# A change to a kernel

A Trainium2 kernel in raw Bass for eight cores. Each change is traced through the code before it is run; then its result is given, and at the end why.

## The inputs

From the reference program:

~~~python
D_MODEL = 1024
BATCH = 8
SEQ = 4096
DEPTH = 2
DEC_BATCH = 8
DEC_SEQ = 32
PAST_LEN = 4096
CHUNK = 64
N_EVEN = (DEPTH + 1) // 2
N_ODD = DEPTH // 2
POOL_GROUPS = 4
POOL_WINDOWS = (2, 4, 8, 16)
POOL_WIDTH = D_MODEL // 2
POOL_GROUP_DIM = POOL_WIDTH // POOL_GROUPS
POOL_HIST = max(POOL_WINDOWS) - 1
ATT_WIDTH = D_MODEL // 2
ATT_HEADS = 8
ATT_HEAD_DIM = ATT_WIDTH // ATT_HEADS
LEFT_CHUNKS = 8
BAND = LEFT_CHUNKS * CHUNK
REL_CLIP = 128
ML_WIDTH = D_MODEL
ML_HEADS = 4
ML_HEAD_DIM = ML_WIDTH // ML_HEADS
EVEN_IN = 2 * POOL_WIDTH + 4 * ATT_WIDTH
ODD_IN = 5 * ML_WIDTH + 2 * ML_HEADS
RMS_EPS = 1e-6
LN_EPS = 1e-6
def setup_inputs(seed: int = 0) -> dict:
    key = jax.random.key(seed)
    ks = jax.random.split(key, 20)
    nrm = jax.random.normal
    f32 = jnp.float32
    cache_rows = min(BAND, PAST_LEN)
    b_i = 0.1 * nrm(ks[16], (N_ODD, ML_HEADS), f32)
    b_f = jnp.linspace(3.0, 6.0, ML_HEADS, dtype=f32)[None, :] + 0.1 * nrm(ks[17], (N_ODD, ML_HEADS), f32)
    return {
        "x_prompt": nrm(ks[0], (BATCH, SEQ, D_MODEL), f32),
        "x_sample": nrm(ks[1], (DEC_BATCH, DEC_SEQ, D_MODEL), f32),
        "cache_pool": nrm(ks[2], (N_EVEN, DEC_BATCH, POOL_HIST, POOL_WIDTH), f32),
        "cache_k": nrm(ks[3], (N_EVEN, DEC_BATCH, cache_rows, ATT_HEADS, ATT_HEAD_DIM), f32),
        "cache_v": nrm(ks[4], (N_EVEN, DEC_BATCH, cache_rows, ATT_HEADS, ATT_HEAD_DIM), f32),
        "state_C": 0.05 * nrm(ks[5], (N_ODD, DEC_BATCH, ML_HEADS, ML_HEAD_DIM, ML_HEAD_DIM), f32),
        "state_n": 0.5 * jnp.abs(nrm(ks[6], (N_ODD, DEC_BATCH, ML_HEADS, ML_HEAD_DIM), f32)),
        "state_m": nrm(ks[7], (N_ODD, DEC_BATCH, ML_HEADS), f32),
        "norm_pre": 1.0 + 0.05 * nrm(ks[8], (DEPTH, D_MODEL), f32),
        "norm_post": 1.0 + 0.05 * nrm(ks[9], (DEPTH, D_MODEL), f32),
        "w_in_even": nrm(ks[10], (N_EVEN, D_MODEL, EVEN_IN), f32) * D_MODEL ** -0.5,
        "w_pool_mix": nrm(ks[11], (N_EVEN, POOL_GROUPS, POOL_GROUP_DIM, POOL_GROUP_DIM), f32) * POOL_GROUP_DIM ** -0.5,
        "pool_scale": 1.0 + 0.1 * nrm(ks[12], (N_EVEN, POOL_WIDTH), f32),
        "rel_bias": 0.5 * nrm(ks[13], (N_EVEN, ATT_HEADS, 2 * REL_CLIP + 1), f32),
        "w_out_even": nrm(ks[14], (N_EVEN, POOL_WIDTH + ATT_WIDTH, D_MODEL), f32) * (POOL_WIDTH + ATT_WIDTH) ** -0.5,
        "w_in_odd": nrm(ks[15], (N_ODD, D_MODEL, ODD_IN), f32) * D_MODEL ** -0.5,
        "b_gate_odd": jnp.concatenate([b_i, b_f], axis=-1),
        "mlstm_norm": 1.0 + 0.05 * nrm(ks[18], (N_ODD, ML_WIDTH), f32),
        "w_out_odd": nrm(ks[19], (N_ODD, ML_WIDTH, D_MODEL), f32) * ML_WIDTH ** -0.5,
    }
~~~

## The kernel

This version passes the check below. Parts that the changes do not touch are left out, as marked.

~~~python
import numpy as np
from contextlib import ExitStack
import concourse.bass as bass
import concourse.mybir as mybir
from concourse.bass_utils import run_bass_kernel_spmd
F32 = mybir.dt.float32
BF16 = mybir.dt.bfloat16
ALU = mybir.AluOpType
AF = mybir.ActivationFunctionType
AX = mybir.AxisListType
D = 1024
T = 4096
NS = 32
NMT = 8
NCH = 32
POOLW = (2, 4, 8, 16)
EPS = 1e-6
class Sig:
    def __init__(self, nc, stack, name, marks, by=1):
        self.name = name
        self.sem = stack.enter_context(nc.semaphore("s_" + name))
        self.marks = marks
        self.by = by
        self.n = 0
        self.layer = 0
# ... lines 26 to 30 left out
    def tick(self, *key):
        self.n += self.by
        self.marks[self.flat(key)] = self.n
        return self.sem, self.by
    def at(self, *key):
        if "second" not in self.marks:
            return self.sem, 1
        return self.sem, self.marks[self.flat(key)]
    def now(self):
        return self.sem, self.n
# ... lines 41 to 44 left out
    def wait_ge(self, sem, value):
        if self.met.get(sem.name, 0) < value:
            self.met[sem.name] = value
            self.e.wait_ge(sem, value)
class Banks:
    def __init__(self, marks, ring, layer=0):
        self.marks = marks
        self.layer = layer
        self.size = ring
        self.area = {}
        self.before = {}
        self.held = {}
        self.n = 0
    def fill(self, key, *areas):
        self.before[key] = [self.held[a] for a in areas if a in self.held]
        for a in areas:
            self.held[a] = key
        self.area[key] = areas
    def ring(self, key):
# ... lines 64 to 76 stand in the diff
    "a_sq", "a_h", "a_bank", "a_tanh", "a_exp", "a_e4", "a_post", "a_kT", "a_m", "a_C", "a_hc", "a_ctr",
    "v_const", "v_e4", "v_hT", "v_V", "v_gate", "v_pool", "v_mix", "v_PT", "v_nrm", "v_att", "v_y",
    "v_m", "v_wv", "v_S", "v_st", "v_C", "v_out", "v_oT", "v_sg",
# ... lines 80 to 86 stand in the diff
W0_COL = {"u": 0, "q": 512, "k": 1024, "V": 1536, "gp": 2048, "ga": 2560}
GROUPS = (((0, 0, 4),), ((-1, 0, 4),), ((-2, 0, 3), (3, 3, 4)), ((-3, 0, 2), (2, 2, 4)), ((-4, 0, 1), (1, 1, 4)))
# ... lines 89 to 93 left out
def l0_order(banks):
    order = []
# ... lines 96 to 98 left out
    def after(n, *s):
        later.append([n, s])
# ... lines 101 to 106 left out
    def dense(item):
        kind = item[0]
        if kind == "call":
            order.extend(s for s in item[1:] if s[0] != "ld" or s[1] < 4 * NMT)
            return
        banks.ring(item)
        order.append(item)
# ... lines 114 to 121 stand in the diff
        return {"hT": 0.45, "mix": 0.25, "call": 0.0, "pool_p": 0.2}.get(item[0], 1.73)
    def in_proj(m):
        items = []
        for j in range(4):
            items.append(("V", m, j))
# ... lines 127 to 154 stand in the diff
                items.append(("out", g, 1))
# ... lines 156 to 164 stand in the diff
        step("sq", g)
        step("h", g)
        step("ld", g + 2)
    for g in (2, 3):
        step("sq", g)
    pending = []
    for r in range(-1, NMT):
        items = round_items(r)
        groups = groups_of(r) if r >= 0 else []
        total = sum(cost(i) for i in items)
        done = 0.0
        spread = len(groups) if r + 1 < NMT else 8
# ... lines 177 to 191 stand in the diff
            dense(items.pop(0))
    while pending:
        pv(banks, order, *pending.pop(0))
    for item in round_items(NMT):
        dense(item)
    while later:
        passed()
    sample_order(banks, order)
    return order
def pv(banks, order, m, hp, j):
    if j == 0:
        banks.fill(("nd", m, hp), "nd")
    order.append(("pv", m, hp, j))
    if j == 4:
        order.append(("norm", m, hp))
def sample_order(banks, order):
# ... lines 208 to 210 left out
    for blk in range(4):
        banks.ring(("kTc", blk))
        order.append(("kTc", blk))
    banks.ring(("s_cpool",))
    order.append(("s_cpool",))
    for kind in ("u", "q", "k", "gp", "ga"):
# ... lines 217 to 222 stand in the diff
    banks.ring(("s_mix",))
    order.append(("s_mix",))
    for hp in range(4):
        banks.fill(("S", "s", hp, 0), "S")
        banks.fill(("nd", "s", hp), "nd")
        order.append(("s_att", hp))
# ... lines 229 to 235 stand in the diff
def rows_of(c):
    return NS if c == "s" else 128
# ... lines 238 to 241 left out
def l1_order(banks):
    order = []
# ... lines 244 to 250 left out
    def after(n, s):
        later.append([n, s])
    def put(s):
        kind = s[0]
        if kind in ("hT", "kT", "outT", "ctr", "cin"):
            banks.ring(s)
        elif kind in ("q", "gate", "k", "v", "o", "z", "out") and s not in banks.area:
            lead(s)
        elif kind in ("S", "gT"):
# ... lines 260 to 265 left out
        if kind in ("q", "gate", "k", "v", "o", "z", "out"):
# ... lines 267 to 287 left out
    def dense(c):
        r = tile_of(c)
        new = tile_chunks(r)[0] == c
        items = [("gate", r)] if new else []
        items += [("k", c, 0), ("k", c, 1), ("o", c, 0), ("z", c, 0), ("o", c, 1), ("z", c, 1), ("v", c, 0), ("v", c, 1)]
        if new:
            items += [("q", r, fc) for fc in range(8)]
        return items
# ... lines 296 to 376 left out
def build_nc(marks):
    nc = bass.Bass("TRN2", target_bir_lowering=False)
    def din(name, shape):
        return nc.dram_tensor(name, shape, F32, kind="ExternalInput").ap()
    def dout(name, shape):
        return nc.dram_tensor(name, shape, F32, kind="ExternalOutput").ap()
# ... lines 383 to 390 left out
    gpre = din("gpre", [128, 2, 8])
    gpost = din("gpost", [128, 2, D])
# ... lines 393 to 395 left out
    pscale = din("pscale", [128, 4])
# ... lines 397 to 399 left out
    corr = din("corr", [128, 4, 16])
    ident = din("ident", [128, 128])
# ... lines 402 to 420 left out
    x1d = nc.dram_tensor("x1d", [T, D], F32, kind="Internal").ap()
    x1sd = nc.dram_tensor("x1sd", [NS, D], F32, kind="Internal").ap()
    with ExitStack() as st:
        S = {n: Sig(nc, st, n, marks) for n in SIGNALS}
# ... lines 425 to 432 left out
        with ExitStack() as st0:
            def sb0(name, shape, dt=F32):
                return st0.enter_context(nc.sbuf_tensor(name, shape, dt))
# ... lines 436 to 438 left out
            E4 = sb0("E4", [128, 8, 4, 128], BF16)
            kR = sb0("kR", [128, 4, 12, 128], BF16)
            Vr = sb0("Vr", [128, 12, 512], BF16)
            qT = sb0("qT", [128, 2, 4, 512], BF16)
            xr = sb0("xr", [128, 2, D])
            h = sb0("h", [128, 2, D], BF16)
# ... lines 445 to 451 stand in the diff
            mixedT = sb0("mixedT", [128, 9, 512], BF16)
            ex = sb0("ex", [128, 3, 2, 512], BF16)
            tg = sb0("tg", [128, 2, 512])
            rr = sb0("rr", [128, 512])
            ysb = sb0("ysb", [128, D])
            xq = sb0("xq", [128, 2, D])
            junk = sb0("junk", [128, D], BF16)
            identf = sb0("identf", [128, 128])
            identb = sb0("identb", [128, 128], BF16)
            gpre_t = sb0("gpre_t", [128, 2, 8])
            gpost_t = sb0("gpost_t", [128, D])
            wmixb = sb0("wmixb", [128, 4, 128], BF16)
            pscale_t = sb0("pscale_t", [128, 4])
            corr_t = sb0("corr_t", [128, 4, 16])
            twos = sb0("twos", [128, 64], BF16)
            nhalf = sb0("nhalf", [128, 1])
            nb = sb0("nb", [128, 8, 2])
# ... lines 469 to 471 left out
            prs = sb0("prs", [128, 2, 2])
            ostg = tA[:, :, 0:512]
            biasf = xq[:].rearrange("p a (h d q) -> p (a h) d q", d=2, q=128)
            maskf = ysb[:, 0:256].rearrange("p (d q) -> p d q", d=2)
            hTs = tg[:, 0, 0:128].bitcast(BF16).rearrange("p (k t) -> p k t", k=8)
            uTs = tg[:, 0, 128:320].rearrange("p (g t) -> p g t", g=4)
            qTs = tg[:, 0, 320:384].bitcast(BF16).rearrange("p (g t) -> p g t", g=4)
            kTs = tg[:, 0, 384:448].bitcast(BF16).rearrange("p (g t) -> p g t", g=4)
            tgs = tg[:, 1, 0:256].rearrange("p (k g t) -> p k g t", k=2, g=4)
# ... lines 481 to 488 left out
            B = Banks(marks, 4)
            order = l0_order(B)
            gs_all = [(m, hp, j) for m in range(NMT) for hp, j in groups_of(m)]
            ex_slot = {k: n % 3 for n, k in enumerate(gs_all)}
            ex_prev = {k: gs_all[n - 3] if n >= 3 else None for n, k in enumerate(gs_all)}
            def bank(key):
# ... lines 495 to 500 stand in the diff
                q = Seq(e)
                def need_free(key):
                    for sv in B.free(key, S):
                        q.wait_ge(*sv)
                def transposes(key, src, n, nt, done):
# ... lines 506 to 509 left out
                    i.then_inc(*S[done].tick(key))
# ... lines 511 to 529 left out
                for s in order:
# ... lines 531 to 587 left out
                    elif kind == "out" and s[1] != "s":
                        g, hf = s[1:]
# ... lines 590 to 654 left out
            def act0(e):
                q = Seq(e)
                def from_bank(key, out, src):
                    q.wait_ge(*S["pe_bank"].at(key))
                    e.copy(out=out, in_=src).then_inc(*S["a_bank"].tick(key))
                    B.emptied(key, S["a_bank"], *key)
                def square_out(key, nt, par):
                    q.wait_ge(*S["pe_out"].at(key))
                    q.wait_ge(*S["a_sq"].now())
# ... lines 664 to 675 stand in the diff
                        q.wait_ge(*S["a_sq"].now())
                        q.wait_ge(*S["a_post"].now())
                        e.activation(out=junk[:], in_=xr[:, g % 2, :], func=AF.Square, scale=1.0 / 32.0, accum_out=ms[:, g:g + 1]).then_inc(*S["a_sq"].tick(g))
                    elif kind == "h":
                        g = s[1]
                        q.wait_ge(*S["g_rs"].at(g))
                        if g >= 2:
                            q.wait_ge(*S["pe_hT"].at("hT", g - 2))
                        e.activation(out=h[:, g % 2, :], in_=xr[:, g % 2, :], func=AF.Copy, scale=rs[:, g:g + 1]).then_inc(*S["a_h"].tick(g))
# ... lines 685 to 742 left out
                    elif kind == "kTc":
                        q.wait_ge(*S["pe_hT"].at(s))
                        src = bank(s).bitcast(BF16).rearrange("p (k t) -> p k t", k=8)[:, 0:4, :]
# ... lines 746 to 749 left out
                    elif kind == "s_feat":
                        src = bank(s)[:, 0:4 * NS].rearrange("p (c t) -> p c t", c=4)
# ... lines 752 to 764 left out
                    elif kind == "s_att":
# ... lines 766 to 770 left out
                        e.activation(out=ex[0:NS, hp % 2, :, 4 * NS:5 * NS], in_=pS[0:NS, :, 4 * NS:5 * NS], func=AF.Exp,
                                     scale=0.125).then_inc(*S["a_exp"].tick("s", hp))
# ... lines 773 to 778 left out
            def tanh_before(s, n):
                return tanhs[tanh_at[s] - n] if tanh_at[s] >= n else None
# ... lines 781 to 787 stand in the diff
                        q.wait_ge(*S["pe_bank"].at("mix", NMT - 1, 3))
                    elif m:
                        q.wait_ge(*S["pe_bank"].at("mix", m - 1, 3))
                    if m == NMT - 1:
                        q.wait_ge(*S["d_o0"].at("v", 3))
                        q.wait_ge(*S["d_o1"].at("k", 3))
# ... lines 794 to 821 stand in the diff
                    q.wait_ge(*S["v_nrm"].now())
                    e.tensor_tensor(out=r, in0=r, in1=gate, op=ALU.mult).then_inc(*S["v_nrm"].tick("rg", m, hp))
                    q.wait_ge(*S["v_nrm"].now())
                    if m == "s" and hp == 0:
                        q.wait_ge(*S["pe_out"].at("out", 4 * NMT - 1, 1))
                    elif m != "s" and m:
# ... lines 828 to 853 stand in the diff
                    if s[0] == "gp":
                        if m:
# ... lines 856 to 864 stand in the diff
                def hT_out(key, out, nt, *ev):
                    q.wait_ge(*S["pe_hT"].at(key))
                    src = bank(key).bitcast(BF16).rearrange("p (k t) -> p k t", k=8)[:, :, 0:nt]
                    e.tensor_tensor(out=out, in0=src, in1=gpre_t[:, 0, :].unsqueeze(2).to_broadcast([128, 8, nt]), op=ALU.mult).then_inc(*S["v_hT"].tick(*ev))
                    B.emptied(key, S["v_hT"], *ev)
# ... lines 870 to 877 stand in the diff
                        q.wait_ge(*S["v_e4"].now())
                    if kind == "hT":
                        g = s[1]
                        hT_out(s, hT[:, :, (g % 4) * 128:(g % 4 + 1) * 128], 128, g)
                    elif kind == "V":
# ... lines 883 to 886 left out
                        e.tensor_copy(out=Vr[:, (4 * m + j) % 12, :], in_=bank(s)).then_inc(*S["v_V"].tick(s))
                        if m < NMT - 1:
# ... lines 889 to 896 stand in the diff
                        q.wait_ge(*S["pe_bank"].at(key))
                        q.wait_ge(*S["v_gate"].at("gp", m, 3))
                        if m:
                            q.wait_ge(*S["pe_out"].at("out", 4 * m - 1, 1))
                        e.scalar_tensor_tensor(out=mixedT[:, g, :], in0=bank(key), scalar=pscale_t[:, g:g + 1], in1=gpT[:, g, :], op0=ALU.mult,
                                               op1=ALU.mult).then_inc(*S["v_mix"].tick(m, g))
                        B.emptied(key, S["v_mix"], m, g)
                    elif kind == "qk":
# ... lines 905 to 911 left out
                        else:
                            i0, i1, d0 = TABLED[j]
                            lo = max(i0, parts(m, j)[0][1])
                            x = ex[:, b, :, lo * 128:i1 * 128].rearrange("p h (i t) -> p h i t", t=128)
                            t = E4[:, h0:h0 + 2, d0 + lo - i0:d0 + i1 - i0, :]
                        e.tensor_tensor(out=x, in0=x, in1=t, op=ALU.mult).then_inc(*S["v_PT"].tick(s[1:]))
# ... lines 918 to 932 stand in the diff
                        q.wait_ge(*S["pe_bank"].at(s))
# ... lines 934 to 940 stand in the diff
                        q.wait_ge(*S["pe_out"].at("out", 4 * NMT - 1, 1))
                        for g in range(4):
                            i = e.scalar_tensor_tensor(out=mixedT[:, g, 0:NS], in0=bank(s)[:, g * NS:(g + 1) * NS], scalar=pscale_t[:, g:g + 1],
                                                       in1=gpT[:, g, 0:NS], op0=ALU.mult, op1=ALU.mult)
                        i.then_inc(*S["v_mix"].tick("s"))
                        B.emptied(s, S["v_mix"], "s")
                    elif kind == "s_att":
# ... lines 948 to 950 left out
                        q.wait_ge(*S["a_e4"].at("s", 1))
# ... lines 952 to 958 left out
            def pool0(e):
                q = Seq(e)
                def sums(m, ut, n):
# ... lines 962 to 964 left out
                    for g in (2, 3):
                        w = POOLW[g]
                        last = ut[:, g, :]
                        base, lo, k, i = 16 - (w - 1), -(w - 1), 1, 0
# ... lines 969 to 972 left out
                        while k < w:
                            lo = lo + k
                            cnt = n - lo
                            hi = base + k
# ... lines 977 to 979 left out
                            last, base, k, i = tB[:, i % 2, :], 0, 2 * k, i + 1
                def rstd(g, nt, col):
                    q.wait_ge(*S["a_sq"].at(g))
                    e.tensor_scalar(out=ms[0:nt, col:col + 1], in0=ms[0:nt, col:col + 1], scalar1=EPS, scalar2=None, op0=ALU.add).then_inc(*S["g_rs"].tick("eps", g))
                    q.wait_ge(*S["g_rs"].now())
                    e.tensor_tensor(out=rs[0:nt, col:col + 1], in0=ms[0:nt, col:col + 1], in1=nhalf[0:nt, :], op=ALU.pow).then_inc(*S["g_rs"].tick(g))
                def post(g, nt, par):
                    q.wait_ge(*S["a_post"].at("out", g, 1))
                    q.wait_ge(*S["g_prs"].now())
                    e.tensor_tensor(out=prs[0:nt, par, 0:1], in0=pms[0:nt, par, 0:1], in1=pms[0:nt, par, 1:2], op=ALU.add).then_inc(*S["g_prs"].tick("sum", g))
                    q.wait_ge(*S["g_prs"].now())
# ... lines 991 to 998 stand in the diff
                e.memset(nhalf[:], -0.5).then_inc(*S["g_set"].tick("nhalf"))
                for kind in ("V", "k", "u", "q", "gp", "ga"):
                    co = W0_COL[kind]
                    e.dma_start(out=W0[:, :, co:co + 512], in_=w0in[:, :, co:co + 512]).then_inc(*S["d_w" + kind].tick(0))
                    if kind == "V":
                        e.memset(uT[:, :, 0:16], 0.0).then_inc(*S["g_set"].tick("uT"))
                        e.memset(twos[:], 2.0).then_inc(*S["g_set"].tick("twos"))
                e.dma_start(out=W0[:, :, 3072:4096], in_=w0out).then_inc(*S["d_wout"].tick(0))
                e.dma_start(out=wmixb[:], in_=wmix).then_inc(*S["d_wmix"].tick(0))
                for s in order:
                    if s[0] == "sq":
                        rstd(s[1], 128, s[1])
                    elif s[0] == "pool":
                        sums(s[1], uT, 512)
                    elif s[0] == "hist":
                        m = s[1]
# ... lines 1015 to 1025 stand in the diff
                        q.wait_ge(*S["pe_pv"].at(NMT - 2, 3, 4))
                        e.dma_start(out=Vr[:, 8:12, :], in_=cv.rearrange("(b p) f -> p b f", p=128)).then_inc(*S["d_cv"].tick(0))
# ... lines 1028 to 1036 stand in the diff
                started = False
                for s in order:
                    kind = s[0]
                    if kind == "ld":
                        g = s[1]
                        if g >= 2:
                            q.wait_ge(*S["a_h"].at(g - 2))
# ... lines 1044 to 1053 stand in the diff
                            e.dma_start(out=biasf[:, 4 * p:4 * p + 4, :, :], in_=biasT[:, 4 * p:4 * p + 4, 0:2, :]).then_inc(*S["d_bias"].tick(p))
                    elif kind == "V" and s[1] == NMT - 1:
                        j = s[2]
                        q.wait_ge(*S["a_bank"].at(s))
                        e.dma_start(out=o_v_p[j * 128:(j + 1) * 128, :], in_=ostg[:, 0, :]).then_inc(*S["d_o0"].tick("v", j))
                    elif kind == "kt":
                        j = s[2]
                        q.wait_ge(*S["a_bank"].at(s))
                        e.dma_start(out=o_k_p[j * 128:(j + 1) * 128, :], in_=ostg[:, 1, :]).then_inc(*S["d_o1"].tick("k", j))
                    elif kind == "pool_p":
                        q.wait_ge(*S["a_bank"].at(s))
                        e.dma_start(out=o_pool_p, in_=ostg[0:15, 0, :]).then_inc(*S["d_o0"].tick("pool_p"))
                    elif kind == "xq":
                        g = s[1]
                        if g >= 2:
                            q.wait_ge(*S["d_y%d" % (g % 2)].at(g - 2))
# ... lines 1070 to 1076 stand in the diff
                    elif kind == "s_x":
                        e.dma_start(out=xr[0:NS, 0, :], in_=xs).then_inc(*S["d_x0"].tick("s"))
                        q.wait_ge(*S["d_y0"].at(4 * NMT - 2))
                        q.wait_ge(*S["d_y1"].at(4 * NMT - 1))
                        e.dma_start(out=biasS_sb, in_=biasS.rearrange("p h d q -> p (h d q)")).then_inc(*S["d_bias"].tick("s"))
                        q.wait_ge(*S["d_o0"].at("pool_p"))
                        e.dma_start(out=ostg[0:15, 0, :], in_=cpool).then_inc(*S["d_o0"].tick("cpool"))
                    elif kind == "s_tok":
                        which = s[1]
                        q.wait_ge(*S["a_bank"].at(s))
                        if which == "ut":
                            e.dma_start(out=o_pool_s, in_=ostg[17:32, 0, :]).then_inc(*S["d_o0"].tick("pool_s"))
                        elif which == "kt":
# ... lines 1090 to 1096 stand in the diff
            with nc.Block() as block:
                block.tensor(pe0)
# ... lines 1099 to 1103 left out
        with ExitStack() as st1:
# ... lines 1105 to 1110 left out
            xr = sb1("xr1", [128, 2, D])
            h = sb1("h1", [128, 2, D], BF16)
            hT = sb1("hT1", [128, 8, 512], BF16)
# ... lines 1114 to 1126 left out
            xq = sb1("xq1", [128, 2, D])
            ysb = sb1("ysb1", [128, D])
            junk = sb1("junk1", [128, D], BF16)
            gpost_t = sb1("gpost1_t", [128, D])
            identf = sb1("identf1", [128, 128])
            identb = sb1("identb1", [128, 128], BF16)
            tri_t = sb1("tri_t", [128, 128])
            gpre_t = sb1("gpre1_t", [128, 2, 8])
# ... lines 1135 to 1149 left out
            prs = sb1("prs1", [128, 2, 2])
# ... lines 1151 to 1178 left out
            def par(r):
                return 1 if r == "s" else r % 2
            def pe1(e):
# ... lines 1182 to 1218 left out
                for s in order1:
# ... lines 1220 to 1257 left out
                    elif kind == "ro":
# ... lines 1259 to 1268 left out
                        for b in range(2):
                            hh = 2 * p + b
# ... lines 1271 to 1309 left out
            def act1(e):
# ... lines 1311 to 1315 left out
                for s in order1:
# ... lines 1317 to 1338 left out
                    elif kind == "k":
                        c, hf = s[1:]
# ... lines 1341 to 1352 left out
                    elif kind in ("o", "z"):
                        c, hf = s[1:]
# ... lines 1355 to 1430 left out
                e.tensor_copy(out=identb[:], in_=identf[:]).then_inc(*S["v_const"].tick("identb1"))
                q.wait_ge(*S["d_c1"].at("consts"))
                e.tensor_scalar(out=bgc[0:4, :], in0=bgc[0:4, :], scalar1=-1.0, scalar2=None, op0=ALU.mult).then_inc(*S["v_const"].tick("nbf"))
                e.tensor_scalar(out=gml_t[:], in0=gml_t[:], scalar1=0.25, scalar2=None, op0=ALU.mult).then_inc(*S["v_const"].tick("gml"))
# ... lines 1435 to 1647 left out
                        e.tensor_tensor(out=a, in0=pms[0:nt, sl2(c), 0:1], in1=pms[0:nt, sl2(c), 1:2], op=ALU.add).then_inc(*S["g_prs"].tick("sum1", c))
                        q.wait_ge(*S["g_prs"].now())
                        e.tensor_scalar(out=a, in0=a, scalar1=EPS, scalar2=None, op0=ALU.add).then_inc(*S["g_prs"].tick("eps1", c))
                        q.wait_ge(*S["g_prs"].now())
                        e.tensor_tensor(out=b, in0=a, in1=nhalf[0:nt, :], op=ALU.pow).then_inc(*S["g_prs"].tick("l1", c))
# ... lines 1653 to 1655 left out
                        e.tensor_tensor(out=x, in0=ysb[0:nt, :], in1=x, op=ALU.add).then_inc(*S["g_res"].tick("l1", c))
# ... lines 1657 to 1735 left out
    corr = np.ones((128, 4, 16), np.float32)
# ... lines 1737 to 1748 left out
        marks = {}
# ... lines 1750 to 1753 left out
    biasT, mask5, biasS, corr = _host_consts(f(rel_bias))
# ... lines 1755 to 1782 left out
    pool_p = gather("pool_p", (15, 512))[None]
# ... lines 1784 to 1789 left out
~~~

## The check

Each version is built for the chip and then run in the instruction-level simulator with its race detector on. The run must end, and the outputs must be finite and agree with the reference within bounds. A version can fail by a data race, a semaphore race, a deadlock, NaN or inf, wrong values, a read of memory that it has not written, or a refusal by the build. The simulator fills memory that was never written with NaN and refuses most reads of bytes that still belong to an earlier tile.

## Change 1, to the kernel above

~~~diff
--- before.py
+++ after.py
@@ -64,13 +64,12 @@
         self.fill(key, self.n % self.size)
         self.n += 1
     def emptied(self, key, sig, *event):
-        self.marks[("emptied", self.layer, key)] = (sig.name,) + event
+        self.marks.setdefault(("emptied", self.layer, key), {})[sig.name] = event
     def free(self, key, sigs):
         out = []
         for k in self.before[key]:
-            ev = self.marks.get(("emptied", self.layer, k))
-            if ev is not None:
-                out.append(sigs[ev[0]].at(*ev[1:]))
+            for name, event in self.marks.get(("emptied", self.layer, k), {}).items():
+                out.append(sigs[name].at(*event))
         return out
 SIGNALS = (
     "pe_hT", "pe_bank", "pe_S", "pe_pv", "pe_out", "pe_kT", "pe_ro", "pe_upd", "pe_outT",
@@ -80,7 +79,7 @@
     "g_set", "g_rs", "g_sum", "g_u", "g_res", "g_prs", "g_ln", "g_zero",
 )
 LOADS = (
-    "d_const", "d_x0", "d_x1", "d_xq0", "d_xq1", "d_y0", "d_y1", "d_o0", "d_o1", "d_bias", "d_mask", "d_small", "d_wmix",
+    "d_ident", "d_gpre", "d_const", "d_x0", "d_x1", "d_xq0", "d_xq1", "d_y0", "d_y1", "d_o0", "d_o1", "d_bias", "d_mask", "d_small", "d_wmix",
     "d_wV", "d_wk", "d_wu", "d_wq", "d_wgp", "d_wga", "d_wout", "d_ck", "d_cv", "d_x1s",
     "d_c1", "d_x10", "d_x11", "d_ctr0", "d_ctr1", "d_n", "d_w1g", "d_w1k", "d_w1o", "d_w1z", "d_w1v", "d_w1q", "d_w1out",
 )
@@ -114,8 +113,10 @@
         passed()
         if kind in ("gp", "ga"):
             after(1, "gate", *item)
-        elif kind == "out" and item[2] == 1:
-            after(1, "post", item[1])
+        elif kind == "out":
+            after(1, "y", *item[1:])
+            if item[2] == 1:
+                after(1, "rms", item[1])
         elif kind == "mix":
             after(1, "mixed", item[1], item[2])
     def cost(item):
@@ -127,28 +128,38 @@
             if m == NMT - 1:
                 items.append(("kt", m, j))
         for kind in ("k", "u", "q", "gp", "ga"):
-            for c in range(3 if kind == "ga" else 4):
+            for c in range(4):
                 items.append((kind, m, c))
             if kind == "u":
                 items.append(("call", ("pool", m)))
-                items.append(("pool_p", m, 0) if m == NMT - 1 else ("call", ("hist", m)))
+                if m == NMT - 1:
+                    items.append(("pool_p", m, 0))
         if m + 1 < NMT:
             g = 4 * (m + 1)
             for at, what in ((4, (("sq", g),)), (6, (("sq", g + 1),)), (9, (("h", g), ("ld", g + 2))), (12, (("h", g + 1), ("ld", g + 3))),
                              (17, (("sq", g + 2),)), (20, (("sq", g + 3),))):
                 items.insert(at, ("call",) + what)
         return items
+    def spread_pool(m, items):
+        at = items.index(("call", ("pool", m))) + 1
+        for g in range(4):
+            at += 1
+            items.insert(at, ("call", ("pooled", m, g)) + ((("hist", m),) if g == 3 and m < NMT - 1 else ()))
+            at += 1
     def round_items(r):
         items = []
-        if 0 <= r < NMT:
-            items.append(("ga", r, 3))
-        for j in range(4):
-            if r + 1 < NMT:
-                g = 4 * (r + 1) + j
-                items.append(("hT", g))
-                if j < 2:
-                    items.append(("call", ("h", g + 2), ("ld", g + 4)))
-            if r >= 1:
+        new = in_proj(r + 1) if r + 1 < NMT else []
+        if new:
+            spread_pool(r + 1, new)
+        g0 = 4 * (r + 1)
+        if new:
+            n = 4 if r + 1 == NMT - 1 else 2
+            first, new = new[:n], new[n:]
+            items.extend([("hT", g0), ("call", ("h", g0 + 2), ("ld", g0 + 4)), ("hT", g0 + 1), ("call", ("h", g0 + 3), ("ld", g0 + 5))])
+            items.extend(first)
+            items.extend([("hT", g0 + 2), ("hT", g0 + 3)])
+        if r >= 1:
+            for j in range(4):
                 g = 4 * (r - 1) + j
                 items.append(("call", ("xq", g)))
                 items.append(("out", g, 0))
@@ -156,9 +167,7 @@
         if 0 <= r < NMT:
             for g in range(4):
                 items.append(("mix", r, g))
-        if r + 1 < NMT:
-            items.extend(in_proj(r + 1))
-        return items
+        return items + new
     for g in (0, 1):
         step("ld", g)
     for g in (0, 1):
@@ -177,15 +186,15 @@
         for n, (hp, j) in enumerate(groups):
             banks.fill(("S", r, hp, j), "S")
             step("qk", r, hp, j)
-            if n == 0:
+            if n < 2:
                 done += cost(items[0])
                 dense(items.pop(0))
-                if pending:
+                if len(pending) == 2:
                     pv(banks, order, *pending.pop(0))
             while items and done < total * (n + 1) / spread - 0.2:
                 done += cost(items[0])
                 dense(items.pop(0))
-            if pending:
+            if len(pending) == 2:
                 pv(banks, order, *pending.pop(0))
             pending.append((r, hp, j))
         while items:
@@ -217,6 +226,8 @@
         banks.ring(("s_feat", kind))
         order.append(("s_feat", kind))
     order.append(("s_pool",))
+    for g in range(4):
+        order.append(("s_pooled", g))
     for kind in ("ut", "kt", "V"):
         banks.ring(("s_tok", kind))
         order.append(("s_tok", kind))
@@ -229,7 +240,8 @@
     for hf in range(2):
         banks.ring(("out", "s", hf))
         order.append(("out", "s", hf))
-    order.append(("post", "s"))
+        order.append(("y", "s", hf))
+    order.append(("rms", "s"))
 CHUNKS = ["s"] + list(range(NCH))
 def tile_of(c):
     return "s" if c == "s" else c // 4
@@ -445,7 +457,7 @@
             hT = sb0("hT", [128, 8, 512], BF16)
             uT = sb0("uT", [128, 4, 528])
             gpT = sb0("gpT", [128, 4, 512], BF16)
-            gaT = sb0("gaT", [128, 4, 512], BF16)
+            gaT = sb0("gaT", [128, 5, 512], BF16)
             pooledT = sb0("pooledT", [128, 4, 512], BF16)
             tA = sb0("tA", [128, 2, 528])
             tB = sb0("tB", [128, 2, 528])
@@ -495,6 +507,8 @@
                 return pD[:, B.area[key][0], :]
             def att_chunk(m, hp):
                 return 4 + hp if hp or m % 2 == 0 else 8
+            def gate_chunk(m, c):
+                return 4 if c == 3 and m % 2 else c
             def w_of(kind):
                 return S["d_w" + {"kt": "k", "ut": "u"}.get(kind, kind)].at(0)
             def pe0(e):
@@ -664,12 +678,15 @@
                     q.wait_ge(*S["a_post"].now())
                     e.activation(out=junk[0:nt, 0:512], in_=bank(key)[0:nt, :], func=AF.Square, scale=1.0 / 32.0,
                                  accum_out=pms[0:nt, par, key[2]:key[2] + 1]).then_inc(*S["a_post"].tick(key))
-                q.wait_ge(*S["v_e4"].at("nb"))
-                for hh in range(8):
-                    q.wait_ge(*S["d_bias"].at(1))
-                    e.activation(out=E4[:, hh, 1:3, :], in_=biasf[:, hh, :, :], func=AF.Exp, bias=nb[:, hh, 0:1], scale=1.0).then_inc(*S["a_e4"].tick(hh))
+                e4_done = False
                 for s in order:
                     kind = s[0]
+                    if kind == "gp" and not e4_done:
+                        e4_done = True
+                        q.wait_ge(*S["v_e4"].at("nb"))
+                        q.wait_ge(*S["d_bias"].at(1))
+                        for hh in range(8):
+                            e.activation(out=E4[:, hh, 1:3, :], in_=biasf[:, hh, :, :], func=AF.Exp, bias=nb[:, hh, 0:1], scale=1.0).then_inc(*S["a_e4"].tick(hh))
                     if kind == "sq":
                         g = s[1]
                         q.wait_ge(*S["d_x%d" % (g % 2)].at(g))
@@ -781,7 +798,7 @@
             biasS_sb = xq[:].rearrange("p a f -> p (a f)")[:, 0:1280]
             def dve0(e):
                 q = Seq(e)
-                def pool(m, ut, n, first):
+                def pool(m):
                     q.wait_ge(*(S["a_bank"].at("u", m, 3) if m != "s" else S["a_bank"].at("s_feat", "u")))
                     if m == "s":
                         q.wait_ge(*S["a_bank"].at("s_cpool"))
@@ -794,28 +811,28 @@
                     elif m == "s":
                         q.wait_ge(*S["d_o0"].at("pool_p"))
                         q.wait_ge(*S["pe_bank"].at("s_cpool"))
-                    for g, w in enumerate(POOLW):
-                        last = ut[:, g, :]
-                        if g < 2:
-                            base, lo, k, i = 16 - (w - 1), -(w - 1), 1, 0
-                            while k < w:
-                                lo = lo + k
-                                cnt = n - lo
-                                hi = base + k
-                                q.wait_ge(*S["v_pool"].now())
-                                e.tensor_tensor(out=tA[:, i % 2, 0:cnt], in0=last[:, hi:hi + cnt], in1=last[:, hi - k:hi - k + cnt],
-                                                op=ALU.add).then_inc(*S["v_pool"].tick("sum", m, g, i))
-                                last, base, k, i = tA[:, i % 2, :], 0, 2 * k, i + 1
+                def pooled(m, g, ut, n, first):
+                    w = POOLW[g]
+                    last = ut[:, g, :]
+                    if g < 2:
+                        base, lo, k, i = 16 - (w - 1), -(w - 1), 1, 0
+                        while k < w:
+                            lo = lo + k
+                            cnt = n - lo
+                            hi = base + k
                             q.wait_ge(*S["v_pool"].now())
-                        else:
-                            q.wait_ge(*S["g_sum"].at(m, g))
-                            last = tB[:, 0 if g == 2 else 1, :]
-                        if first:
-                            q.wait_ge(*S["d_const"].at(5))
-                            e.tensor_tensor(out=last[:, 0:16], in0=last[:, 0:16], in1=corr_t[:, g, :], op=ALU.mult).then_inc(*S["v_pool"].tick("corr", m, g))
-                            q.wait_ge(*S["v_pool"].now())
-                        e.scalar_tensor_tensor(out=pooledT[:, g, 0:n], in0=last[:, 0:n], scalar=1.0 / w, in1=ut[:, g, 16:16 + n], op0=ALU.mult,
-                                               op1=ALU.subtract).then_inc(*S["v_pool"].tick(m, g))
+                            e.tensor_tensor(out=tA[:, i % 2, 0:cnt], in0=last[:, hi:hi + cnt], in1=last[:, hi - k:hi - k + cnt],
+                                            op=ALU.add).then_inc(*S["v_pool"].tick("sum", m, g, i))
+                            last, base, k, i = tA[:, i % 2, :], 0, 2 * k, i + 1
+                        q.wait_ge(*S["v_pool"].now())
+                    else:
+                        q.wait_ge(*S["g_sum"].at(m, g))
+                        last = tB[:, 0 if g == 2 else 1, :]
+                    if first:
+                        e.tensor_tensor(out=last[:, 0:16], in0=last[:, 0:16], in1=corr_t[:, g, :], op=ALU.mult).then_inc(*S["v_pool"].tick("corr", m, g))
+                        q.wait_ge(*S["v_pool"].now())
+                    e.scalar_tensor_tensor(out=pooledT[:, g, 0:n], in0=last[:, 0:n], scalar=1.0 / w, in1=ut[:, g, 16:16 + n], op0=ALU.mult,
+                                           op1=ALU.subtract).then_inc(*S["v_pool"].tick(m, g))
                 def norm(m, hp, n, r, gate, out, key):
                     q.wait_ge(*S["pe_pv"].at(*key))
                     e.reciprocal(out=r, in_=pDn[:, 0:n]).then_inc(*S["v_nrm"].tick("rc", m, hp))
@@ -828,26 +845,27 @@
                         q.wait_ge(*S["pe_out"].at("out", 4 * m - 1, 1) if hp else S["pe_out"].at("out", 4 * m - 5, 1) if m >= 2 else S["v_nrm"].now())
                     e.tensor_tensor(out=out, in0=pN[:, 0:n], in1=r, op=ALU.mult).then_inc(*S["v_att"].tick(m, hp))
                     B.emptied(("nd", m, hp), S["v_att"], m, hp)
-                def post(g, nt, par):
-                    q.wait_ge(*S["g_prs"].at(g))
+                def y(g, hf, nt):
+                    key = ("out", g, hf)
+                    q.wait_ge(*S["a_post"].at(key))
                     if g == "s":
                         q.wait_ge(*S["g_res"].at(4 * NMT - 1))
                     elif g:
                         q.wait_ge(*S["g_res"].at(g - 1))
-                    for hf in range(2):
-                        key = ("out", g, hf)
-                        e.scalar_tensor_tensor(out=ysb[0:nt, hf * 512:(hf + 1) * 512], in0=bank(key)[0:nt, :], scalar=prs[0:nt, par, 1:2],
-                                               in1=gpost_t[0:nt, hf * 512:(hf + 1) * 512], op0=ALU.mult, op1=ALU.mult).then_inc(*S["v_y"].tick(g, hf))
-                        B.emptied(key, S["v_y"], g, hf)
-                q.wait_ge(*S["d_const"].at(0))
+                    e.tensor_tensor(out=ysb[0:nt, hf * 512:(hf + 1) * 512], in0=bank(key)[0:nt, :], in1=gpost_t[0:nt, hf * 512:(hf + 1) * 512],
+                                    op=ALU.mult).then_inc(*S["v_y"].tick(g, hf))
+                    B.emptied(key, S["v_y"], g, hf)
+                q.wait_ge(*S["d_ident"].at(0))
                 e.tensor_copy(out=identb[:], in_=identf[:]).then_inc(*S["v_const"].tick("identb"))
-                q.wait_ge(*S["d_small"].at(0))
-                e.tensor_scalar(out=nb[:], in0=nb[:], scalar1=-1.0, scalar2=None, op0=ALU.mult).then_inc(*S["v_e4"].tick("nb"))
-                q.wait_ge(*S["d_const"].at(5))
-                e.tensor_scalar(out=pscale_t[:], in0=pscale_t[:], scalar1=0.5, scalar2=None, op0=ALU.mult).then_inc(*S["v_const"].tick("pscale"))
-                q.wait_ge(*S["d_mask"].at(0))
-                for d in (0, 3):
-                    e.tensor_copy(out=E4[:, :, d, :], in_=maskf[:, 1, :].unsqueeze(1).to_broadcast([128, 8, 128])).then_inc(*S["v_e4"].tick("mask", d))
+                q.wait_ge(*S["d_gpre"].at(0))
+                def tables():
+                    q.wait_ge(*S["d_const"].at("all"))
+                    e.tensor_scalar(out=pscale_t[:], in0=pscale_t[:], scalar1=0.5, scalar2=None, op0=ALU.mult).then_inc(*S["v_const"].tick("pscale"))
+                    q.wait_ge(*S["d_small"].at(0))
+                    e.tensor_scalar(out=nb[:], in0=nb[:], scalar1=-1.0, scalar2=None, op0=ALU.mult).then_inc(*S["v_e4"].tick("nb"))
+                    q.wait_ge(*S["d_mask"].at(0))
+                    for d in (0, 3):
+                        e.tensor_copy(out=E4[:, :, d, :], in_=maskf[:, 1, :].unsqueeze(1).to_broadcast([128, 8, 128])).then_inc(*S["v_e4"].tick("mask", d))
                 def gate(s):
                     m, c = s[1:]
                     q.wait_ge(*S["a_tanh"].at(s))
@@ -856,9 +874,10 @@
                             q.wait_ge(*S["v_mix"].at(m - 1, 3))
                         out = gpT[:, c, :]
                     else:
-                        if m:
-                            q.wait_ge(*S["v_nrm"].at("rg", m - 1, c))
-                        out = gaT[:, c, :]
+                        before = m - 2 if c == 3 else m - 1
+                        if before >= 0:
+                            q.wait_ge(*S["v_nrm"].at("rg", before, c))
+                        out = gaT[:, gate_chunk(m, c), :]
                     e.scalar_tensor_tensor(out=out, in0=tg[:, tanh_slot(s), :], scalar=1.0, in1=bank(s), op0=ALU.add,
                                            op1=ALU.mult).then_inc(*S["v_gate"].tick(s))
                     B.emptied(s, S["v_gate"], *s)
@@ -870,8 +889,11 @@
                 e4_done = False
                 for s in order:
                     kind = s[0]
-                    if kind == "qk" and not e4_done:
+                    if s == ("pooled", 0, 0):
+                        tables()
+                    elif kind == "qk" and not e4_done:
                         e4_done = True
+                        q.wait_ge(*S["v_const"].now())
                         q.wait_ge(*S["a_e4"].at(7))
                         e.tensor_tensor(out=E4[:, :, 1, :], in0=E4[:, :, 1, :], in1=maskf[:, 0, :].unsqueeze(1).to_broadcast([128, 8, 128]),
                                         op=ALU.mult).then_inc(*S["v_e4"].tick("d0"))
@@ -889,8 +911,10 @@
                             B.emptied(s, S["v_V"], *s)
                     elif kind == "gate":
                         gate(s[1:])
-                    elif kind == "pool":
-                        pool(s[1], uT, 512, s[1] == 0)
+                    elif kind == "pooled":
+                        if s[2] == 0:
+                            pool(s[1])
+                        pooled(s[1], s[2], uT, 512, s[1] == 0)
                     elif kind == "mixed":
                         m, g = s[1:]
                         key = ("mix", m, g)
@@ -918,15 +942,15 @@
                     elif kind == "norm":
                         m, hp = s[1:]
                         q.wait_ge(*S["v_gate"].at("ga", m, hp))
-                        norm(m, hp, 512, rr[:, :], gaT[:, hp, :], mixedT[:, att_chunk(m, hp), :], (m, hp, 4))
-                    elif kind == "post":
-                        post(s[1], 128 if s[1] != "s" else NS, s[1] % 2 if s[1] != "s" else 0)
+                        norm(m, hp, 512, rr[:, :], gaT[:, gate_chunk(m, hp), :], mixedT[:, att_chunk(m, hp), :], (m, hp, 4))
+                    elif kind == "y":
+                        y(s[1], s[2], 128 if s[1] != "s" else NS)
                     elif kind == "s_hT":
                         hT_out(s, hTs[:, :, :], NS, "s")
                     elif kind == "s_feat" and s[1] in ("gp", "ga"):
                         q.wait_ge(*S["a_tanh"].at(s))
                         src = bank(s)[:, 0:4 * NS].rearrange("p (c t) -> p c t", c=4)
-                        e.scalar_tensor_tensor(out=(gpT if s[1] == "gp" else gaT)[:, :, 0:NS], in0=tgs[:, 0 if s[1] == "gp" else 1, :, :], scalar=1.0, in1=src,
+                        e.scalar_tensor_tensor(out=(gpT if s[1] == "gp" else gaT)[:, 0:4, 0:NS], in0=tgs[:, 0 if s[1] == "gp" else 1, :, :], scalar=1.0, in1=src,
                                                op0=ALU.add, op1=ALU.mult).then_inc(*S["v_gate"].tick(s))
                         B.emptied(s, S["v_gate"], *s)
                     elif kind == "s_tok" and s[1] == "V":
@@ -934,7 +958,9 @@
                         q.wait_ge(*S["v_pool"].now())
                         e.tensor_copy(out=Vs, in_=bank(s)[0:NS, :]).then_inc(*S["v_V"].tick("s"))
                     elif kind == "s_pool":
-                        pool("s", uTs, NS, False)
+                        pool("s")
+                    elif kind == "s_pooled":
+                        pooled("s", s[1], uTs, NS, False)
                     elif kind == "s_mix":
                         q.wait_ge(*S["pe_bank"].at(s))
                         q.wait_ge(*S["v_gate"].at("s_feat", "gp"))
@@ -991,8 +1017,11 @@
                     e.tensor_scalar(out=prs[0:nt, par, 0:1], in0=prs[0:nt, par, 0:1], scalar1=EPS, scalar2=None, op0=ALU.add).then_inc(*S["g_prs"].tick("eps", g))
                     q.wait_ge(*S["g_prs"].now())
                     e.tensor_tensor(out=prs[0:nt, par, 1:2], in0=prs[0:nt, par, 0:1], in1=nhalf[0:nt, :], op=ALU.pow).then_inc(*S["g_prs"].tick(g))
-                def residual(g, nt, x):
+                def residual(g, nt, par, x):
                     q.wait_ge(*S["v_y"].at(g, 1))
+                    q.wait_ge(*S["g_prs"].now())
+                    e.tensor_scalar(out=ysb[0:nt, :], in0=ysb[0:nt, :], scalar1=prs[0:nt, par, 1:2], scalar2=None, op0=ALU.mult).then_inc(*S["g_res"].tick("scale", g))
+                    q.wait_ge(*S["g_res"].now())
                     e.tensor_tensor(out=x, in0=ysb[0:nt, :], in1=x, op=ALU.add).then_inc(*S["g_res"].tick(g))
                 def load_w(name, dst, cols):
                     e.dma_start(out=W0[:, :, cols], in_=dst).then_inc(*S[name].tick(0))
@@ -1015,11 +1044,11 @@
                         q.wait_ge(*S["v_pool"].at(m, 3))
                         q.wait_ge(*S["g_sum"].now())
                         e.tensor_copy(out=uT[:, :, 1:16], in_=uT[:, :, 513:528]).then_inc(*S["g_u"].tick(m))
-                    elif s[0] == "post" and s[1] != "s":
+                    elif s[0] == "rms" and s[1] != "s":
                         g = s[1]
                         post(g, 128, g % 2)
                         q.wait_ge(*S["d_xq%d" % (g % 2)].at(g))
-                        residual(g, 128, xq[:, g % 2, :])
+                        residual(g, 128, g % 2, xq[:, g % 2, :])
                     elif s[0] == "s_x":
                         q.wait_ge(*S["a_h"].at(4 * NMT - 1))
                         e.dma_start(out=ckb, in_=ck.rearrange("(b p) f -> p b f", p=128)).then_inc(*S["d_ck"].tick(0))
@@ -1028,9 +1057,9 @@
                         rstd("s", NS, 32)
                     elif s[0] == "s_pool":
                         sums("s", uTs, NS)
-                    elif s[0] == "post":
+                    elif s[0] == "rms":
                         post("s", NS, 0)
-                        residual("s", NS, xr[0:NS, 0, :])
+                        residual("s", NS, 0, xr[0:NS, 0, :])
                 fence(q, 0)
             def sp0(e):
                 q = Seq(e)
@@ -1044,10 +1073,10 @@
                         e.dma_start(out=xr[:, g % 2, :], in_=xp[g * 128:(g + 1) * 128, :]).then_inc(*S["d_x%d" % (g % 2)].tick(g))
                     if kind == "sq" and not started:
                         started = True
-                        e.dma_start(out=identf[:], in_=ident).then_inc(*S["d_const"].tick(0))
-                        for n, (dst, src) in enumerate(((gpre_t[:], gpre), (gpost_t[:], gpost[:, 0, :]), (pscale_t[:], pscale), (corr_t[:], corr))):
-                            q.wait_ge(*S["d_const"].now())
-                            e.dma_start(out=dst, in_=src).then_inc(*S["d_const"].tick(n + 2))
+                        e.dma_start(out=identf[:], in_=ident).then_inc(*S["d_ident"].tick(0))
+                        e.dma_start(out=gpre_t[:], in_=gpre).then_inc(*S["d_gpre"].tick(0))
+                        for dst, src in ((pscale_t[:], pscale), (corr_t[:], corr), (gpost_t[:], gpost[:, 0, :])):
+                            e.dma_start(out=dst, in_=src).then_inc(*S["d_const"].tick("all"))
                         e.dma_start(out=nb[:], in_=biasT[:, :, 2, 0:2]).then_inc(*S["d_small"].tick(0))
                         e.dma_start(out=maskf, in_=mask5[:, 0:5:4, :]).then_inc(*S["d_mask"].tick(0))
                         for p in range(2):
@@ -1070,7 +1099,7 @@
                         else:
                             q.wait_ge(*S["a_e4"].at(7))
                         e.dma_start(out=xq[:, g % 2, :], in_=xp[g * 128:(g + 1) * 128, :]).then_inc(*S["d_xq%d" % (g % 2)].tick(g))
-                    elif kind == "post" and s[1] != "s":
+                    elif kind == "rms" and s[1] != "s":
                         g = s[1]
                         q.wait_ge(*S["g_res"].at(g))
                         e.dma_start(out=x1d[g * 128:(g + 1) * 128, :], in_=xq[:, g % 2, :]).then_inc(*S["d_y%d" % (g % 2)].tick(g))
@@ -1090,7 +1119,7 @@
                             e.dma_start(out=o_k_s, in_=ostg[0:NS, 1, :]).then_inc(*S["d_o1"].tick("k_s"))
                         else:
                             e.dma_start(out=o_v_s, in_=ostg[0:NS, 0, :]).then_inc(*S["d_o0"].tick("v_s"))
-                    elif kind == "post":
+                    elif kind == "rms":
                         q.wait_ge(*S["g_res"].at("s"))
                         e.dma_start(out=x1sd, in_=xr[0:NS, 0, :]).then_inc(*S["d_x1s"].tick("out"))
                 fence(q, 0)
~~~

### Trace

**Step 1. Hunks in order.**
- `emptied`/`free`: one release event per signal name for a PSUM bank key, instead of one per key.
- LOADS: new DMA semaphores `d_ident` and `d_gpre`.
- `after`: `post` splits into `("y", g, hf)` and `("rms", g)`.
- `in_proj`: `ga` gets all four chunks. `pool_p` stays right behind the `pool` call, and `hist` moves.
- `spread_pool`: inserts `("pooled", m, g)` items.
- - `round_items`: two V items, or on the last tile four V and kt items, come before the last hT pair, and `ga r 3` leaves the head.
- Group loop: `pv` lags by two groups. The sample order gets `s_pooled`, `y` and `rms`.
- `gaT` grows from four to five chunks (1 KiB per partition), with `gate_chunk`.
- ACT: the E4 exps move to the first `gp`.
- DVE: `pool(m)` keeps only waits, `pooled` does the sums, `y` drops the `prs` factor, and the table setup moves into `tables()`.
- GpSimd: `residual` scales `ysb` itself.
- SP: constants go to three semaphores, and `post` becomes `rms`.

**Step 2. Release events.** Could two signals for one key lose an order? `setdefault(...)[sig.name] = event` keeps all of them, and `free` waits on each. That is stricter than before. Closed.

**Step 3. Constants.** Three DMAs tick `d_const` under `"all"` with no wait between them. Can a partial sum satisfy the wait? `tick` overwrites the mark, leaving 48, and 48 is the full total of the three. The DMA page of the Trainium skill says an intermediate count says nothing about which bytes have landed, but only the full 48 is waited for. `d_ident` and `d_gpre` carry one DMA each. `corr_t`, `gpost_t` and `pscale_t` are first used on DVE behind the `d_const` wait of `tables()`, which runs at `("pooled", 0, 0)`. `pscale_t` is read by `mixed` after `q.wait_ge(*S["v_const"].now())` at the first `qk`. Closed by that wait.

**Step 4. E4.** ACT at the first `gp` waits for `v_e4` "nb", which DVE issues at `("pooled", 0, 0)`. In `in_proj(0)` the list after u3 runs pool, sq, pooled0, q0, pooled1, q1, pooled2, sq, pooled3, then q2, q3, gp. So `tables()` precedes `gp`, and nothing there needs a later ACT item. No cycle.

**Step 5. gaT.** Chunk 3 uses slot 3 on even m and slot 4 on odd m, and waits for `rg(m-2, 3)`. Chunks 0 to 2 wait for `rg(m-1, c)`. Does `norm(m-1, 2)` come before `gate(m, 2)` on DVE despite the longer pv lag? With 20 groups, (hp 2, j 4) is index 14 and is popped at n = 16. `ga` chunk 2 comes near cost 61.8 of 65.3, at about n = 18. The order holds.

**Step 6. y, rms, residual.** `y(g, hf)` waits for `a_post` of its half, so ACT's square and the DVE read of the bank are ordered. It also waits for `g_res(g-1)`, so GpSimd has finished with `ysb`. `residual` waits for `v_y(g, 1)` and `g_prs.now()`, multiplies, waits for `g_res.now()`, then adds. All its operands lie in SBUF, which GpSimd may use. Closed, and algebraically the factor is the same.

**Step 7. uT history.** `hist` rides behind `pooled(m, 3)` and waits for `v_pool(m, 3)`. For m = 7 there is none. Closed.

**Step 8. Where pool_p now stands.** For m = 7 the items are `("call", ("pool", 7))` and `("pool_p", 7, 0)`. `spread_pool` takes `at = index(pool) + 1`, adds one and inserts. The result is pool, pool_p, pooled0, q0, pooled1, q1, pooled2, q2, pooled3. Formerly the DVE did all four pool groups at `pool`, ahead of `pool_p`; now they all follow it.

What does that touch? `ostg = tA[:, :, 0:512]`. SP sends `ostg[0:15, 0, :]` after `a_bank` of `pool_p`, so ACT writes `tA[:, 0, :]` there. DVE's `pooled(7, 0)` and `pooled(7, 1)` write and read `tA[:, i % 2, ...]`.

**Step 9. Which way are these two ordered?** DVE's waits in `pool(7)` are `a_bank u`, `pe_bank mix 6 3`, `d_o0 v 3` and `d_o1 k 3`. None concerns `pool_p`, so DVE does not go after ACT's write. ACT's `pool_p` lines are left out. The earlier version passes a race detector, so its ACT copy (or PE's matmul feeding it) must be ordered after the last DVE read of `tA`, which ends with the `v_pool` tick of `(7, 1)` or a later one. The diff changes no such line. By inference, ACT or PE stands at `pool_p` until DVE reaches at least `pooled(7, 1)`.

**Step 10. Does DVE reach pooled(7, 1) without ACT passing pool_p?** A `qk` between them would stop it. Round 6 costs: 28 projection items at 1.73 = 48.44; pool_p 0.2; hT 1.8; out 13.84; mix 1.0; total 65.28. Over 20 groups (four hp, five j) that is 3.264 per group.

Cost before `pool_p`: hT 1.8 + out 13.84 + mix 1.0 + V and kt 13.84 + k 6.92 + u 6.92 = 44.32. The limit is 3.264(n+1) − 0.2.
- n = 12: limit 42.23. Before u3 the sum is 42.59, so the loop stops.
- n = 13: limit 45.50. u3 brings 44.32, pool and pool_p bring 44.52, pooled0 is free, q0 brings 46.25. The loop stops before pooled1.
- n = 14: `step("qk", 6, ...)` comes first, and only then pooled1.

Even with another group count near this, pool_p through q2 costs 5.39, more than one step of 3.264, so pooled3 is always behind another `qk`.

**Step 11. The cycle.** DVE at that `qk` executes `tensor_tensor(out=x, in0=x, in1=t)` on `ex`, which ACT's exp of the same group writes. The wait sits in left-out lines, but the read needs it. ACT's exp stands after `pool_p` in the same `order` that each engine walks, and the PSUM page of the Trainium skill calls the ScalarE and VectorE queues strict FIFO. So ACT waits at `pool_p` for `v_pool(7, 1)` or later; DVE waits at `qk(6, group 14)` for `a_exp`; and that exp is behind `pool_p`. If PE holds the wait instead, its score matmul for that group is equally behind it. Neither side moves.

**Step 12. Correction and alternative.** Step 9 is an inference and not a printed line. If the ordering is absent or follows an earlier tick, ACT's write to `tA[:, 0, :]` meets DVE's sums unordered, which would be a race. That would have shown in the passing version too, since its DVE waits were the same.

**Step 13. Remaining places.** Early V items read hT columns 0 and 1 only, which are written by the first two hT items. n = 4 on the last tile is V0, kt0, V1, kt1, which fits. Sample `gaT[:, 0:4, 0:NS]` matches four chunks. `s_pooled` comes before `s_tok`, so sample pooling does not repeat the inversion.

**Step 14. Weighing.** Everything up to round 6 appears ordered. The inversion of `pool_p` against `pooled(7, 1..3)` is met on every schedule, because it lies in program order. The forecast is a deadlock between ACT and DVE in round 6, with a data race on `tA` as the lesser possibility.

Verdict before the run: it deadlocks (chance of passing: 10 in 100).

### Result

The version failed with a data race.

~~~text
RaceCondition: Single-core race (core 0)
WRITE(pms) without proper synchronization with prior op READ(pms) which is Pool instruction #56, but this WRITE is only synchronized with Pool instructions through #54.
Prior Instruction I-7612 :  PL TensorTensor out=[dt.float32@prs_set:[[4, 128], [1, 1]]] in=[dt.float32@pms_set:[[4, 128], [1, 1]], dt.float32@pms_set+1:[[4, 128], [1, 1]]] op=AluOpType.add  update:S[s_g_prs]++1
Current Instruction I-5098 : ACT Activation out=[dt.bfloat16@junk_set:[[1024, 128], [1, 512]], dt.float32@pms_set:[[4, 128], [1, 1]]] in=[dt.float32@pD_set+1024:[[2048, 128], [1, 512]], 0, 0.03125, 0] func=ActivationFunctionType.Square  update:S[s_a_post]++1
~~~

## Trying a fix

The message's current instruction is ACT's `Square` into one `pms` column. The prior one is Pool #56, the `add` in `post` that reads both columns; ACT is ordered only through Pool #54. `pms` has two slots, so out g rewrites what `post(g - 2)` reads. Formerly DVE emptied the bank after `g_prs.at(g)`; the four-bank ring carried that to PE and ACT. The change's `q.wait_ge(*S["a_post"].at(key))` drops it: `y(g - 2)` knows only `g_res(g - 3)`. With `pms` kept at two slots, a repair must order each square after the sum two row groups back, for the sample after group 30. Waiting at the writer keeps `y` early. Steps 8 to 11 find a second fault: `pool_p` precedes the pooled sums. ACT's copy likely waits for them, so `pool_p` moves behind `pooled(7, 3)`.

~~~diff
--- before.py
+++ after.py
@@ -133,6 +133,4 @@
             if kind == "u":
                 items.append(("call", ("pool", m)))
-                if m == NMT - 1:
-                    items.append(("pool_p", m, 0))
         if m + 1 < NMT:
             g = 4 * (m + 1)
@@ -147,4 +145,6 @@
             items.insert(at, ("call", ("pooled", m, g)) + ((("hist", m),) if g == 3 and m < NMT - 1 else ()))
             at += 1
+        if m == NMT - 1:
+            items.insert(at, ("pool_p", m, 0))
     def round_items(r):
         items = []
@@ -675,4 +675,7 @@
                 def square_out(key, nt, par):
                     q.wait_ge(*S["pe_out"].at(key))
+                    before = 4 * NMT - 2 if key[1] == "s" else key[1] - 2
+                    if before >= 0:
+                        q.wait_ge(*S["g_prs"].at("sum", before))
                     q.wait_ge(*S["a_sq"].now())
                     q.wait_ge(*S["a_post"].now())
~~~

ACT now passes Pool's sum of the same slot before either square writes it. `rms(g - 2)` stands before `out(g, 0)` in the shared order and depends only on earlier items, so no cycle arises. Pool chains every `g_prs` increment. The moved `pool_p` again follows all four sums and keeps its cost and ring use. The remaining risk is a left-out wait that relied on the old `g_prs` order, or on the single-group `pv` lag; no printed line shows one. Chance of passing: 71 in 100.

The patched version deadlocked.

~~~text
DeadlockException: Deadlock detected!
simulate(): machine quiescent with 5 timeline(s) still parked — deadlock:
  Core 0: ACT waits for PE, PE waits for DVE, DVE waits for ACT.
  Core 0: ACT is stuck at I-6045 (EventSemaphore, just before kernel.py:682): s_pe_out (Sem104) is 48 and must be >= 49. PE I-4063 (Matmult, kernel.py:541) would add 1, but comes 9 instructions after I-4054, where PE is stuck; 17 more instructions would add to it.
  Core 0: PE is stuck at I-4054 (EventSemaphore, just before kernel.py:541): s_v_att (Sem130) is 27 and must be >= 28. DVE I-7323 (TensorTensor, kernel.py:849) would add 1, but comes 11 instructions after I-7312, where DVE is stuck; 8 more instructions would add to it.
[cut]
~~~

### A second try, on top of the first

The first fault is gone, and a deadlock that it hid now shows; the message is cut after the PE entry. PE needs `v_att` 28, the norm of (6, 3), before the 49th `pe_out`, `out(24, 0)`. Round 7 has no projection items, so its first items are `xq` 24 and that out. At n = 0 the n < 2 branch emits the free `xq`, then pv(6, 3, 3); the limit 14.84 / 8 - 0.2 = 1.655 then admits the out. The change's lag of two leaves pv(6, 3, 4) and its norm behind qk(7, 1). DVE there likely waits for ACT's exp, behind ACT's square. A repair must emit both old pvs before any round 7 out. Holding only the loop fails: n = 1 emits an item before its pv. Earlier rounds are padded by hT and V.

~~~diff
--- before.py
+++ after.py
@@ -188,9 +188,10 @@
             step("qk", r, hp, j)
             if n < 2:
-                done += cost(items[0])
-                dense(items.pop(0))
+                if r + 1 < NMT:
+                    done += cost(items[0])
+                    dense(items.pop(0))
                 if len(pending) == 2:
                     pv(banks, order, *pending.pop(0))
-            while items and done < total * (n + 1) / spread - 0.2:
+            while items and (n or r + 1 < NMT) and done < total * (n + 1) / spread - 0.2:
                 done += cost(items[0])
                 dense(items.pop(0))
~~~

Round 7 now runs qk(7, 0), pv(6, 3, 3), qk(7, 1), pv(6, 3, 4) and the norm, and only then `out(24, 0)`. The lag of two stays. Outs are still spent by n = 8, before norm(7, 1) at n = 11 needs `out(27, 1)`. Earlier rounds keep their order. The risk left is the last round and the sample part, which the stopped run had not reached, where another lost ordering may show. Chance of passing: 77 in 100.

The patched version passed the check.

The run confirms the two orderings together (not run on a chip). It cures the race and the round 7 deadlock. The `pool_p` hunk rests on a left-out ACT wait and was not tested alone. The first forecast's "no printed line shows one" missed what the printed group loop does: with a lag of two it puts `out(24, 0)` ahead of pv(6, 3, 4). The PE wait on `v_att` that this meets is in left-out lines and came to light in the message.

## Why change 1 failed

Two rules decide the case. First, `pms` has one slot per parity, so the squares of `out` g+2 must follow Pool's sum of g. The message gives that rule, and the overview page of the Trainium skill calls unsynchronised access by independent engines a real hazard. Before the change the order came through the banks: in rounds 1 to 6 an `hT` item stood before each row group, and for the last two groups of a round the one just before `("out", g+2, 0)` took the bank of `("out", g, 1)`, so PE had met that release before it issued the out. In round 7, where the outs follow in succession, `("out", g+2, 0)` of those last two groups itself took the bank of `("out", g, 0)`. Either release then carried `g_prs.at(g)`. On a chip, if ACT came first, the sum would use wrong squares (not run).

Second, an item may not stand in `order` before work that it needs, directly or through another engine, when its own engine must issue that work later. `out(24, 0)` on PE needs the norm of (6, 3), which needs PE's pv(6, 3, 4). Before the change a single group was pending when round 7 began, and it was issued right after `("ga", 7, 3)`, which then headed the round, ahead of `xq` and every out.

The trace in hindsight. Step 6 went wrong. It quoted `y` waiting for `a_post` and closed after checking `ysb` and the bank, but never asked who rewrites `pms`. Step 1 had noted that `y` drops the `prs` factor; the removed `q.wait_ge(*S["g_prs"].at(g))` went with it and was not followed. Step 2 is true of the bookkeeping in `emptied` and `free`, but it did not ask what `v_y` proves, and that had become weaker. Step 14's "Everything up to round 6 appears ordered" is thus false.

The deadlock of steps 8 to 11 is neither shown nor refuted: no run kept that order past the race, because the first patch moved `pool_p` along with the new wait. The sums recount correctly: 44.32, 65.28, 45.50, 46.25. The deadlock that did show was another one, in round 7. The trace set the longer `pv` lag against the gates in step 5, but not against the `out` items, which come first in that round.

Step 5 is off by one: the sum before `ga` chunk 2 is 61.82, just above the n = 18 limit of 61.816, so it falls at n = 19; its conclusion stands.

To carry over. When a change removes a cross-engine wait ahead of an instruction whose tick other engines wait for, such as one that frees a PSUM bank, list every buffer whose reuse was ordered only through that tick, and find for each the ordering that now puts its rewrite after its last read. When a change delays an item in a shared order, look in every round, the first and last above all, for a consumer that now comes before it.
